# Finer hand-off of the modulated rows to TensorE, merged and dropped semaphores, and revised filler matmuls

A Trainium2 kernel in raw Bass, reviewed for correctness before it was run.

## The reference

~~~python
import jax, jax.numpy as jnp
from jax import lax
import numpy as np
D_MODEL = 1024
BATCH = 1
SEQ = 128
DEPTH = 1
DEC_BATCH = 1
DEC_SEQ = 256
PAST_LEN = 128
GRID_W = 64
ATTN_HEADS = 8
KV_HEADS = 2
HEAD_DIM = 64
ATTN_WIDTH = ATTN_HEADS * HEAD_DIM
KV_WIDTH = KV_HEADS * HEAD_DIM
ROPE_THETA = 10000.0
Q_BLOCK = 128
GLA_HEADS = 4
GLA_DK = 64
GLA_DV = 128
GLA_K_WIDTH = GLA_HEADS * GLA_DK
GLA_V_WIDTH = GLA_HEADS * GLA_DV
GLA_GATE_RANK = 16
GLA_TAU = 16.0
GLA_CHUNK = 64
N_BRANCHES = 2
IN_WIDTHS = (ATTN_WIDTH, KV_WIDTH, KV_WIDTH, GLA_K_WIDTH, GLA_K_WIDTH, GLA_V_WIDTH, GLA_V_WIDTH,
             2 * GLA_GATE_RANK, N_BRANCHES * D_MODEL)
IN_TOTAL = (ATTN_WIDTH + 2 * KV_WIDTH + 2 * GLA_K_WIDTH + 2 * GLA_V_WIDTH
            + 2 * GLA_GATE_RANK + N_BRANCHES * D_MODEL)
N_GROUPS = 4
EXPERTS_PER_GROUP = 8
N_EXPERTS = N_GROUPS * EXPERTS_PER_GROUP
D_EXPERT = 256
TOP_K_INNER = 2
DEEPNORM_ALPHA = (2.0 * DEPTH) ** 0.25
DEEPNORM_BETA = (8.0 * DEPTH) ** -0.25
LN_EPS = 1e-6
RMS_EPS = 1e-6
kernel_name = "hybrid_gqa_gla_hmoe_diffusion_step"
def _ln_f32(x):
    xf = x.astype(jnp.float32)
    mu = jnp.mean(xf, axis=-1, keepdims=True)
    var = jnp.mean(jnp.square(xf - mu), axis=-1, keepdims=True)
    return (xf - mu) * lax.rsqrt(var + LN_EPS)
def ln_plain(x):
    return _ln_f32(x).astype(x.dtype)
def ln_affine(x, g, b):
    return (_ln_f32(x) * g.astype(jnp.float32) + b.astype(jnp.float32)).astype(x.dtype)
def rms_norm(x, g):
    xf = x.astype(jnp.float32)
    y = xf * lax.rsqrt(jnp.mean(jnp.square(xf), axis=-1, keepdims=True) + RMS_EPS)
    return (y * g.astype(jnp.float32)).astype(x.dtype)
def rope_1d(x, pos):
    half = x.shape[-1] // 2
    inv = ROPE_THETA ** (-jnp.arange(half, dtype=jnp.float32) / half)
    ang = pos[:, None] * inv[None, :]
    cos = jnp.cos(ang)[None, :, None, :]
    sin = jnp.sin(ang)[None, :, None, :]
    x1, x2 = x[..., :half], x[..., half:]
    return jnp.concatenate([x1 * cos - x2 * sin, x2 * cos + x1 * sin], axis=-1)
def axial_rope(x):
    n = x.shape[1]
    rows = n // GRID_W
    row = jnp.repeat(jnp.arange(rows, dtype=jnp.float32), GRID_W)
    col = jnp.tile(jnp.arange(GRID_W, dtype=jnp.float32), rows)
    half = HEAD_DIM // 2
    xf = x.astype(jnp.float32)
    out = jnp.concatenate([rope_1d(xf[..., :half], row), rope_1d(xf[..., half:], col)], axis=-1)
    return out.astype(x.dtype)
def block_attention(q, k, v):
    b, s, h, hd = q.shape
    kv = k.shape[2]
    g = h // kv
    nb = s // Q_BLOCK
    kf = k.astype(jnp.float32)
    vf = v.astype(jnp.float32)
    qb = q.astype(jnp.float32).reshape(b, nb, Q_BLOCK, kv, g, hd).transpose(1, 0, 2, 3, 4, 5)
    scale = hd ** -0.5
    def one_block(qblk):
        sc = jnp.einsum('bqkgd,btkd->bkgqt', qblk, kf) * scale
        p = jax.nn.softmax(sc, axis=-1)
        return jnp.einsum('bkgqt,btkd->bqkgd', p, vf)
    ob = lax.map(one_block, qb)
    return ob.transpose(1, 0, 2, 3, 4, 5).reshape(b, s, h * hd).astype(q.dtype)
def gla_chunked(q, k, v, logg, s0):
    b, n, h, dk = q.shape
    dv = v.shape[-1]
    nc = n // GLA_CHUNK
    def chunks(t):
        return t.reshape(b, nc, GLA_CHUNK, h, t.shape[-1]).transpose(1, 0, 3, 2, 4)
    mask = jnp.tril(jnp.ones((GLA_CHUNK, GLA_CHUNK), dtype=bool))
    def step(state, inp):
        qc, kc, vc, gc = inp
        cum = jnp.cumsum(gc, axis=2)
        q_t = qc * jnp.exp(cum)
        k_t = kc * jnp.exp(-cum)
        a = jnp.where(mask, jnp.einsum('bhcd,bhsd->bhcs', q_t, k_t), 0.0)
        o = jnp.einsum('bhcd,bhde->bhce', q_t, state) + jnp.einsum('bhcs,bhse->bhce', a, vc)
        last = cum[:, :, -1:, :]
        new_state = (jnp.exp(last[:, :, 0, :])[..., None] * state
                     + jnp.einsum('bhsd,bhse->bhde', kc * jnp.exp(last - cum), vc))
        return new_state, o
    s_fin, o = lax.scan(step, s0, (chunks(q), chunks(k), chunks(v), chunks(logg)))
    o = o.transpose(1, 0, 3, 2, 4).reshape(b, n, h, dv)
    return o, s_fin
def hier_moe(h, lp):
    b, n, d = h.shape
    t = h.reshape(b * n, d)
    lg = (t @ lp['router_group_w'] + lp['router_group_b']).astype(jnp.float32)
    pg = jax.nn.softmax(lg, axis=-1)
    pg_top, g_idx = lax.top_k(pg, 1)
    le = (t @ lp['router_expert_w'] + lp['router_expert_b']).astype(jnp.float32)
    le = le.reshape(b * n, N_GROUPS, EXPERTS_PER_GROUP)
    le_sel = jnp.einsum('tg,tge->te', jax.nn.one_hot(g_idx[:, 0], N_GROUPS, dtype=jnp.float32), le)
    top_v, top_i = lax.top_k(le_sel, TOP_K_INNER)
    w = jax.nn.softmax(top_v, axis=-1) * pg_top
    e_idx = g_idx * EXPERTS_PER_GROUP + top_i
    comb = jnp.einsum('tk,tke->te', w, jax.nn.one_hot(e_idx, N_EXPERTS, dtype=jnp.float32)).astype(t.dtype)
    y = jnp.zeros_like(t)
    for e in range(N_EXPERTS):
        hid = jax.nn.silu(t @ lp['exp_w_gate'][e]) * (t @ lp['exp_w_up'][e])
        y = y + comb[:, e:e + 1] * (hid @ lp['exp_w_down'][e])
    return y.reshape(b, n, d)
def trunk_layer(x, mod, lp, latent, ctx_k, ctx_v, s0_fwd, s0_bwd):
    b, n, _ = x.shape
    f32 = jnp.float32
    sh1, sc1, g1, sh2, sc2, g2 = jnp.split(mod, 6, axis=-1)
    h = ln_plain(x) * (1 + sc1) + sh1
    offs = [int(o) for o in np.cumsum(IN_WIDTHS)[:-1]]
    q_a, k_a, v_a, q_g, k_g, v_g, r_g, lr, mg = jnp.split(h @ lp['w_in'], offs, axis=-1)
    q_a = rms_norm(q_a.reshape(b, n, ATTN_HEADS, HEAD_DIM), lp['q_norm'])
    k_a = rms_norm(k_a.reshape(b, n, KV_HEADS, HEAD_DIM), lp['k_norm'])
    v_a = v_a.reshape(b, n, KV_HEADS, HEAD_DIM)
    if latent:
        keys = jnp.concatenate([axial_rope(k_a), ctx_k.astype(k_a.dtype)], axis=1)
        vals = jnp.concatenate([v_a, ctx_v.astype(v_a.dtype)], axis=1)
        q_a = axial_rope(q_a)
    else:
        keys, vals = k_a, v_a
    attn = block_attention(q_a, keys, vals)
    qg = q_g.reshape(b, n, GLA_HEADS, GLA_DK).astype(f32) * (GLA_DK ** -0.5)
    kg = k_g.reshape(b, n, GLA_HEADS, GLA_DK).astype(f32)
    vg = v_g.reshape(b, n, GLA_HEADS, GLA_DV).astype(f32)
    z = jnp.einsum('bnjr,jrd->bnjd', lr.reshape(b, n, 2, GLA_GATE_RANK), lp['gla_w_gate']) + lp['gla_b_gate']
    logg = (jax.nn.log_sigmoid(z.astype(f32)) / GLA_TAU).reshape(b, n, 2, GLA_HEADS, GLA_DK)
    o_f, s_f = gla_chunked(qg, kg, vg, logg[:, :, 0], s0_fwd.astype(f32))
    o_b, s_b = gla_chunked(jnp.flip(qg, axis=1), jnp.flip(kg, axis=1), jnp.flip(vg, axis=1),
                           jnp.flip(logg[:, :, 1], axis=1), s0_bwd.astype(f32))
    o = rms_norm(o_f + jnp.flip(o_b, axis=1), lp['gla_norm']).astype(h.dtype).reshape(b, n, GLA_V_WIDTH)
    gla = o * jax.nn.silu(r_g)
    gates = jax.nn.sigmoid(mg.reshape(b, n, N_BRANCHES, D_MODEL))
    merged = gates[:, :, 0] * (attn @ lp['w_br_attn']) + gates[:, :, 1] * (gla @ lp['w_br_gla'])
    x = ln_affine(DEEPNORM_ALPHA * x + g1 * (merged @ lp['w_out']), lp['ln1_g'], lp['ln1_b'])
    h2 = ln_plain(x) * (1 + sc2) + sh2
    x = ln_affine(DEEPNORM_ALPHA * x + g2 * hier_moe(h2, lp), lp['ln2_g'], lp['ln2_b'])
    return x, k_a, v_a, s_f.astype(x.dtype), s_b.astype(x.dtype)
def setup_inputs(seed: int = 0) -> dict:
    key = jax.random.key(seed)
    ks = jax.random.split(key, 32)
    def nrm(k, shape, scale):
        return jax.random.normal(k, shape, jnp.float32) * scale
    D = D_MODEL
    return {
        'x_prompt': nrm(ks[0], (BATCH, SEQ, D), 1.0),
        'x_sample': nrm(ks[1], (DEC_BATCH, DEC_SEQ, D), 1.0),
        'cache_k': nrm(ks[2], (DEC_BATCH, DEPTH, PAST_LEN, KV_HEADS, HEAD_DIM), 1.0),
        'cache_v': nrm(ks[3], (DEC_BATCH, DEPTH, PAST_LEN, KV_HEADS, HEAD_DIM), 1.0),
        'state_gla_fwd': nrm(ks[4], (DEC_BATCH, DEPTH, GLA_HEADS, GLA_DK, GLA_DV), 1.0),
        'state_gla_bwd': nrm(ks[5], (DEC_BATCH, DEPTH, GLA_HEADS, GLA_DK, GLA_DV), 1.0),
        'c': nrm(ks[6], (DEC_BATCH, D), 1.0),
        'c_ctx': nrm(ks[7], (D,), 1.0),
        'w_ada': nrm(ks[8], (DEPTH, D, 6 * D), 0.5 * D ** -0.5),
        'b_ada': nrm(ks[9], (DEPTH, 6 * D), 0.02),
        'w_in': nrm(ks[10], (DEPTH, D, IN_TOTAL), D ** -0.5),
        'q_norm': 1.0 + nrm(ks[11], (DEPTH, HEAD_DIM), 0.02),
        'k_norm': 1.0 + nrm(ks[12], (DEPTH, HEAD_DIM), 0.02),
        'gla_w_gate': nrm(ks[13], (DEPTH, 2, GLA_GATE_RANK, GLA_K_WIDTH), GLA_GATE_RANK ** -0.5),
        'gla_b_gate': nrm(ks[14], (DEPTH, 2, GLA_K_WIDTH), 0.1),
        'gla_norm': 1.0 + nrm(ks[15], (DEPTH, GLA_DV), 0.02),
        'w_br_attn': nrm(ks[16], (DEPTH, ATTN_WIDTH, D), ATTN_WIDTH ** -0.5),
        'w_br_gla': nrm(ks[17], (DEPTH, GLA_V_WIDTH, D), GLA_V_WIDTH ** -0.5),
        'w_out': nrm(ks[18], (DEPTH, D, D), DEEPNORM_BETA * D ** -0.5),
        'ln1_g': 1.0 + nrm(ks[19], (DEPTH, D), 0.02),
        'ln1_b': nrm(ks[20], (DEPTH, D), 0.02),
        'router_group_w': nrm(ks[21], (DEPTH, D, N_GROUPS), D ** -0.5),
        'router_group_b': nrm(ks[22], (DEPTH, N_GROUPS), 0.01),
        'router_expert_w': nrm(ks[23], (DEPTH, D, N_EXPERTS), D ** -0.5),
        'router_expert_b': nrm(ks[24], (DEPTH, N_EXPERTS), 0.01),
        'exp_w_gate': nrm(ks[25], (DEPTH, N_EXPERTS, D, D_EXPERT), D ** -0.5),
        'exp_w_up': nrm(ks[26], (DEPTH, N_EXPERTS, D, D_EXPERT), D ** -0.5),
        'exp_w_down': nrm(ks[27], (DEPTH, N_EXPERTS, D_EXPERT, D), DEEPNORM_BETA * D_EXPERT ** -0.5),
        'ln2_g': 1.0 + nrm(ks[28], (DEPTH, D), 0.02),
        'ln2_b': nrm(ks[29], (DEPTH, D), 0.02),
    }
def reference(x_prompt, x_sample, cache_k, cache_v, state_gla_fwd, state_gla_bwd, c, c_ctx,
              w_ada, b_ada, w_in, q_norm, k_norm, gla_w_gate, gla_b_gate, gla_norm,
              w_br_attn, w_br_gla, w_out, ln1_g, ln1_b, router_group_w, router_group_b,
              router_expert_w, router_expert_b, exp_w_gate, exp_w_up, exp_w_down, ln2_g, ln2_b):
    b_ctx = x_prompt.shape[0]
    zero_state = jnp.zeros((b_ctx, GLA_HEADS, GLA_DK, GLA_DV), jnp.float32)
    x_ctx = x_prompt
    x_lat = x_sample
    ks_new, vs_new, sf_new, sb_new = [], [], [], []
    for l in range(DEPTH):
        lp = {
            'w_in': w_in[l], 'q_norm': q_norm[l], 'k_norm': k_norm[l],
            'gla_w_gate': gla_w_gate[l], 'gla_b_gate': gla_b_gate[l], 'gla_norm': gla_norm[l],
            'w_br_attn': w_br_attn[l], 'w_br_gla': w_br_gla[l], 'w_out': w_out[l],
            'ln1_g': ln1_g[l], 'ln1_b': ln1_b[l],
            'router_group_w': router_group_w[l], 'router_group_b': router_group_b[l],
            'router_expert_w': router_expert_w[l], 'router_expert_b': router_expert_b[l],
            'exp_w_gate': exp_w_gate[l], 'exp_w_up': exp_w_up[l], 'exp_w_down': exp_w_down[l],
            'ln2_g': ln2_g[l], 'ln2_b': ln2_b[l],
        }
        mod_ctx = (jax.nn.silu(c_ctx) @ w_ada[l] + b_ada[l])[None, None, :]
        x_ctx, k_l, v_l, sf_l, sb_l = trunk_layer(x_ctx, mod_ctx, lp, False, None, None, zero_state, zero_state)
        ks_new.append(k_l)
        vs_new.append(v_l)
        sf_new.append(sf_l)
        sb_new.append(sb_l)
        mod_lat = (jax.nn.silu(c) @ w_ada[l] + b_ada[l])[:, None, :]
        x_lat, _, _, _, _ = trunk_layer(x_lat, mod_lat, lp, True, cache_k[:, l], cache_v[:, l],
                                        state_gla_fwd[:, l], state_gla_bwd[:, l])
    new_cache_k = jnp.stack(ks_new, axis=1)
    new_cache_v = jnp.stack(vs_new, axis=1)
    new_state_gla_fwd = jnp.stack(sf_new, axis=1)
    new_state_gla_bwd = jnp.stack(sb_new, axis=1)
    return (x_ctx, x_lat, new_cache_k, new_cache_v, new_state_gla_fwd, new_state_gla_bwd)
_drawn_inputs = setup_inputs
def setup_inputs(seed=0):
    import zlib
    import numpy as np
    out = dict(_drawn_inputs(seed))
    spreads = {}
    factors = {'cache_k': 8.0,
     'cache_v': 8.0,
     'state_gla_fwd': 8.0,
     'state_gla_bwd': 8.0,
     'q_norm': 8.0,
     'k_norm': 9.678,
     'gla_norm': 59.711,
     'ln1_g': 7.746,
     'ln1_b': 8.079,
     'router_group_b': 64.0,
     'router_expert_b': 64.0,
     'ln2_g': 7.449,
     'ln2_b': 8.016,
     'router_group_w': 3.969,
     'router_expert_w': 3.969,
     'exp_w_gate': 3.767,
     'exp_w_up': 3.447,
     'exp_w_down': 3.471}
    for name, (base, spread) in spreads.items():
        noise = np.random.default_rng([zlib.crc32(name.encode()), seed]).standard_normal(out[name].shape)
        drawn = base * np.exp(spread * noise) if base else spread * noise
        out[name] = __import__('jax').numpy.asarray(drawn.astype(out[name].dtype))
    for name, factor in factors.items():
        out[name] = (out[name] * factor).astype(out[name].dtype)
    return out
~~~

## The kernel before

This version passed the check below.

Parts that the change does not touch are left out, as marked.

~~~python
import numpy as np
from contextlib import ExitStack
import concourse.bass as bass
from concourse import mybir
fp32 = mybir.dt.float32
u32 = mybir.dt.uint32
ALU = mybir.AluOpType
ACT = mybir.ActivationFunctionType
AX = mybir.AxisListType
P = 128
D = 1024
KT = D // P
N_LAT, N_CTX, N_PAST = 256, 128, 128
LAT_TILES, TILES = N_LAT // P, (N_LAT + N_CTX) // P
CTX = TILES - 1
TOKENS = TILES * P
HALF = 512
HEADS, KV, HD = 8, 2, 64
GH, DK, DV = 4, 64, 128
PAIRS = GH // 2
CHUNK = 64
RANK = 16
GROUPS, EPG, NE, DE = 4, 8, 32, 256
TOPK = 2
SLOT_ROWS = 64
ROUNDS = TOKENS // SLOT_ROWS
ALPHA = 2.0 ** 0.25
EPS = 1e-6
TAU = 16.0
BIG = 1.0e30
IN_WIDTHS = (HEADS * HD, KV * HD, KV * HD, GH * DK, GH * DK, GH * DV, GH * DV, 2 * RANK, 2 * D)
OFF = [0]
for _w in IN_WIDTHS:
    OFF.append(OFF[-1] + _w)
KVL = 2 * KV * HD + 2 * RANK
CONSTS = dict(ident=P, incl_f=P, incl_b=P, excl_f=P, excl_b=P, before=P, ones=P,
              chunks=2, selcol=2, ropeC=LAT_TILES * HD, ropeS=LAT_TILES * HD,
              iota=NE, iota_rows=P, ids=TOPK * TILES * 2, unused=2 * NE, mhalf=8)
EMPTY = 4096.0
CAT = {}
# ... lines 41 to 44 left out
NCONST = _at
LAST = 2
LAST_TILE = TILES - 1
CHECK = 28
SERIAL = 29
# ... lines 50 to 90 left out
WEIGHTS = ([("ada", 0)]
           + [(x, 0) for x in ("kvl", "gqk", "vg", "q", "rg")] + [("mg", n) for n in range(4)]
           + [("br", n) for n in range(2)])
MGC = 4
PROJ = [(x, n, i) for x, n in WEIGHTS if x in ("kvl", "gqk", "vg", "q", "rg") for i in range(TILES)] \
    + [("mg", n, c) for n in range(4) for c in range(MGC)]
FIRST_MG = 5 * TILES
HEAD_JOBS = [(i, h) for i in (2, 0, 1) for j in range(HEADS // KV) for h in (j, j + HEADS // KV)]
AFTER = {j: [] for j in range(len(PROJ))}
# ... lines 100 to 114 left out
LAG = 2
PAIRED = HEADS // KV
ATT_ORDER = {2: 1, 0: 2, 1: 3}
# ... lines 118 to 126 left out
    AFTER[_j] += [("score", _n) for _n in (2 * _m, 2 * _m + 1) if _n < len(HEAD_JOBS)]
for _n, _j in zip(range(4, 12), (2, 4, 6, 7, 8, 10, 11, 13)):
    AFTER[_j].insert(0, ("ada", _n))
AFTER[8].insert(0, ("rows", 0))
AFTER[14].append(("rows", 1))
for _j, _i in ((14, 2), (17, 0), (20, 1)):
    AFTER[_j] += [("gout2", _i)]
    AFTER[_j + 1] += [("gout3", _i)]
SIG_JOB = FIRST_MG + 12
SIG_BULK = (slice(0, 4), slice(8, 12), slice(4, 8), slice(12, 13))
SIG_READY = [2] * 4 + [4, 5, 6, 7]
STEPS = [x for j in range(len(PROJ)) for x in AFTER[j]]
FILL_START = 6
FILL_CUM = (1, 0, 0)
FILL_NORM, FILL_ROUTER, FILL_RANK = 4, 6, 1
class Banks:
    def __init__(self, ring, banks, full, read, jobs, uses, known=None):
        self.at = dict(known or {})
        for n, job in enumerate(jobs):
            b = ring[n % len(ring)]
            self.at[job] = (banks[b], full[b], read[b], uses[b])
            uses[b] += 1
    def bank(self, *job):
        return self.at[job][0]
    def claim(self, pe, *job):
        bank, _, read, k = self.at[job]
        if k:
            pe.wait_ge(read, k)
        return bank
    def filled(self, ins, *job):
        ins.then_inc(self.at[job][1], 1)
# ... lines 158 to 165 left out
HALVED = ("kvl", "gqk")
# ... lines 167 to 197 left out
WO_COLS = {(n, i): slice(n * HALF, (n + 1) * HALF) for i in range(TILES) for n in range(2)}
# ... lines 199 to 202 left out
FIRST_SLOTS = 1
def program(nc, T):
    ctx = ExitStack()
    with ctx:
        def sb(name, shape, dt=fp32):
            return ctx.enter_context(nc.sbuf_tensor(name, shape, dt))
        def sem(name):
            return ctx.enter_context(nc.semaphore(name))
# ... lines 211 to 237 left out
        W = sb("W", [P, 2, KT * HALF])
        X = sb("X", [P, 24576])
# ... lines 240 to 259 left out
        E = carve(3, 2, GH * DK)
# ... lines 261 to 266 left out
        A = carve(2, GH, P)
# ... lines 268 to 298 left out
        SLOTW = 3 * KT * DE
        Wflat = W[:, :, :].rearrange("p a b -> p (a b)")
        eslot = [X[:, s * SLOTW:(s + 1) * SLOTW] for s in range(3)] + [Wflat[:, 0:SLOTW]]
        NSLOT = len(eslot)
        OVER = 2
        NY = 2
        KD = KT * DE
# ... lines 306 to 308 left out
        PARTED = NSLOT + 1
# ... lines 310 to 314 left out
        NBUF = len(ebuf)
# ... lines 316 to 324 left out
        G = y0[:, 0:NSLOT * HALF].rearrange("p (b n) -> p b n", b=NSLOT)
# ... lines 326 to 368 left out
        h2_d = nc.dram_tensor("h2_rows", [TOKENS * 2, HALF], fp32).ap()
        mod_d = nc.dram_tensor("modulation_rows", [2, 8 * HALF], fp32).ap()
        yp_d = nc.dram_tensor("pair_rows", [TOPK * TOKENS * 2, HALF], fp32).ap()
        banks = [ctx.enter_context(nc.psum_tensor(f"bank{i}", [P, HALF], fp32)) for i in range(8)]
        full = [sem(f"bank{i}_full") for i in range(8)]
        read = [sem(f"bank{i}_read") for i in range(8)]
        uses = [0] * 8
        first = Banks(list(first_jobs().values()), banks, full, read, list(first_jobs()), uses)
        main = Banks((0, 1), banks, full, read, main_jobs(), uses, first.at)
        last = Banks((0, 1, 4, 5), banks, full, read, last_jobs(), uses)
        expert0 = Banks((1,), banks, full, read, [("rows",)], uses)
        side = Banks((2, 7, 3), banks, full, read, side_jobs(), uses, first.at)
        outb = [banks[4], banks[5], banks[6]]
        gub = [banks[5], banks[2]]
        acc = [[banks[0], banks[3]], [banks[4], banks[7]], [banks[5], banks[2]]]
        S = {n: sem(n) for n in (
            "consts_in cond_in params_in states_in zeros_set cond_exp cond_silu x_normed pow_asked "
            "pow_done dve_step small_in kprepped qk_decayed at_masked intra_done gla_full gla_read "
            "negmax_ready q_ready pv_done att_ready p_ready gated merged_ready mg_sig ln1_in h2_ready "
            "h2_stored exp_asked exp_done ln2_in both_ready rank_ready zeros_g lexp logg_ready "
            "onehot_ready tables_full idx_ready xTe_full xTe_ready gu_full silu_ready hid_ready hT_full "
            "hT_ready y_full y_ready moe_done ctx_out out_ready out_done table_step z_ready added "
            "settled mod_stored mod_in gate2_in slots_done round_done weights_asked weights_full "
            "w_step cleared zeros_y tok_in sel_ready alpha_ready acc_full gate_in up_in ctx_added").split()}
        x_in = [sem(f"x_in{i}") for i in range(TILES)]
        xr_in = [sem(f"xr_in{i}") for i in range(TILES)]
        fin_in = [sem(f"fin_in{i}") for i in range(TILES)]
        w_in = [sem(f"w_in{j}") for j in range(2)]
        w_free = [sem(f"w_free{j}") for j in range(2)]
        early_in = {n: sem(f"early_in{n}") for n in (1, 2, 3)}
        ada_in = [sem(f"ada_in{b}") for b in range(3)]
        half_in = {kind: sem(f"half_in_{kind}") for kind in HALVED}
        h_ready = [sem(f"h_ready{g}") for g in range(2)]
        wout_in = [sem(f"wout_in{j}") for j in range(2)]
        b_in = [sem(f"b_in{j}") for j in range(4)]
        ew_in = [sem(f"ew_in{j}") for j in range(len(ebuf))]
        ed_in = [sem(f"ed_in{j}") for j in range(len(ebuf))]
        O = {n: sem(f"over_{n}") for n in (
            "xTe_full xTe_ready gu_full silu_ready hid_ready hT_full hT_ready y_full y_ready gw_step idx_ready "
# ... lines 408 to 410 left out
        WJ = {w: j for j, w in enumerate(WEIGHTS)}
# ... lines 412 to 440 left out
        SENT = NE - LAST
# ... lines 442 to 451 left out
        def _(sp):
            sp.dma_start(cst[:, :], T["consts"][:, 0:NCONST]).then_inc(S["consts_in"], 16)
            def small_loads():
                sp.wait_ge(S["zeros_set"], 5)
                sp.wait_ge(S["zeros_g"], 3)
                for dst, src in ((qnorm, T["q_norm"]), (knorm, T["k_norm"]), (gnorm, T["gla_norm"]),
                                 (zbias, T["gla_b_gate"].rearrange("a j n -> a (j n)"))):
                    sp.dma_start(dst[:, :], src.to_broadcast([P, dst.shape[1]])).then_inc(S["params_in"], 16)
                sp.dma_start(rbias[:, 0:GROUPS], T["router_group_b"].to_broadcast([P, GROUPS])).then_inc(S["params_in"], 16)
                sp.dma_start(rbias[:, GROUPS:GROUPS + NE], T["router_expert_b"].to_broadcast([P, NE]))\
                    .then_inc(S["params_in"], 16)
                sp.dma_start(wrouter[:, :, 0:GROUPS], T["router_group_w"][0].rearrange("(p k) n -> p k n", k=KT))\
                    .then_inc(S["params_in"], 16)
                sp.dma_start(wrouter[:, :, GROUPS:GROUPS + NE], T["router_expert_w"][0].rearrange("(p k) n -> p k n", k=KT))\
                    .then_inc(S["small_in"], 16)
# ... lines 467 to 493 left out
            for j, (kind, n) in enumerate(WEIGHTS):
# ... lines 495 to 514 left out
                else:
# ... lines 516 to 519 left out
                    sp.dma_start(w[:, 1], T["w_br_gla"][0].rearrange("(k p) n -> p k n", p=P)[:, :, cols])\
                        .then_inc(w_in[j % 2], 16)
            sp.wait_ge(S["att_ready"], TILES)
            side.wait_read(sp, "gT", 1)
            sp.wait_ge(S["ctx_out"], 16 * 6)
# ... lines 525 to 535 left out
            load_part(sp, "exp_w_gate", 0, PARTED, PARTED, ew_in[PARTED])
            sp.wait_ge(S["merged_ready"], KT)
            load_part(sp, "exp_w_up", 1, PARTED, PARTED, ew_in[PARTED])
            for n in range(3):
# ... lines 540 to 542 left out
            load_down(sp, 2, 2, ed_in[2])
            sp.wait_ge(S["h2_ready"], TILES)
            load_gate_up(sp, 4, 4, ew_in[4])
            load_down(sp, 4, 4, ed_in[4])
# ... lines 547 to 550 left out
            for j in range(2):
                sp.dma_start(early_gate[j], gate6[:, 4 * j:4 * j + 4, :]).then_inc(S["gate_in"], 16)
            def refill_down(n):
                if n >= NBUF:
                    sp.wait_ge(S["y_full"], n - NBUF + 1)
                load_down(sp, n, n % NBUF, ed_in[n % NBUF])
            for n in range(NBUF, NE):
# ... lines 558 to 567 left out
                if n == NBUF:
                    sp.dma_start(tokr, T["consts"][:, NCONST:]).then_inc(S["tok_in"], 16)
                if n != NBUF + 1:
                    refill_down(n - 1 if NBUF < n <= SERIAL else n)
            def again(r):
                sp.wait_ge(S["round_done"], r)
                settle(sp)
                with sp.Fori(0, NE) as it:
# ... lines 576 to 594 left out
        def _(pool):
# ... lines 596 to 637 left out
            for i in range(TILES):
                power(1)
                power(1)
                pool.wait_ge(S["h2_ready"], i + 1)
                pool.dma_start(h2_d[i * 2 * P:(i + 1) * 2 * P, :].rearrange("(p h) n -> p (h n)", h=2), xr(i))\
                    .then_inc(S["h2_stored"], 16)
# ... lines 644 to 648 left out
            def scatter_rows(n, landed):
                pool.indirect_dma_start(yp_d, bass.IndirectOffsetOnAxis(ap=sidx[:, n:n + 1], axis=0),
                                        Yo[:, n % NY, :], None,
                                        bounds_check=2 * TOPK * TOKENS - 1, oob_is_err=False)\
                    .then_inc(landed, 16)
            nc.gpsimd.memset(Yo[:, 0:NY, :], 0.0).then_inc(S["zeros_y"], 1)
            pool.wait_ge(S["idx_ready"], 1)
            for n in range(1, NSLOT):
                gather_rows(n)
            pool.wait_ge(S["zeros_y"], 1)
            pool.wait_ge(S["idx_ready"], 2)
            for n in range(SENT, NE):
# ... lines 661 to 697 left out
            for s in range(NY):
                pool.wait_ge(scattered[s], SENT // NY * 16)
            pool.wait_ge(S["cleared"], 16 * LAST)
            pool.sem_inc(S["moe_done"], 1)
            pool.wait_ge(fin_in[CTX], 32)
            nc.gpsimd.tensor_tensor(fin(CTX, 0), fin(CTX, 0), fin(CTX, 1), ALU.add).then_inc(S["ctx_added"], 1)
            for i in range(TILES):
                power(1)
        @block.vector
        def _(dve):
            V = nc.vector
# ... lines 709 to 732 left out
                return V.bn_stats(stats[:, g, :], src[:, g * HALF:(g + 1) * HALF])
            def norm_affine(src, dst, gain, shift, have_stats=0, halves=None):
                if not have_stats:
                    half_stats(src, 0)
                    step(half_stats(src, 1))
                chunks = have_stats or 2
                step(V.bn_aggr(mv[:, :], stats[:, 0:chunks, :].rearrange("p a b -> p (a b)")))
                ask_power(ss[:, 0:1], mv[:, 1:2], 1.0, EPS)
                step(V.scalar_tensor_tensor(dst, src, mv[:, 0:1], gain, ALU.subtract, ALU.mult))
                dve.wait_ge(S["pow_done"], powers[0])
                if halves is not None:
                    half = lambda a, o: a.rearrange("p (q o c) -> p o q c", o=2, c=4)[:, o]
                    for o in range(2):
                        ins = V.scalar_tensor_tensor(halves[:, o], half(dst, o), rstd[:, 0:1], half(shift, o),
                                                     ALU.mult, ALU.add)
                    return ins
                return V.scalar_tensor_tensor(dst, dst, rstd[:, 0:1], shift, ALU.mult, ALU.add)
            def per_head(src, h):
                return src.rearrange("p (h d) -> p h d", h=h)
            def rms(src, h, w, scale, shift, gain):
                n = h * w
                step(V.tensor_tensor(t1[:, 0:n], src, src, ALU.mult))
                step(V.tensor_reduce(ss[:, 0:h], per_head(t1[:, 0:n], h), AX.X, ALU.add))
                power(ss[:, 0:h], ss[:, 0:h], scale, shift)
                step(V.tensor_tensor(per_head(src, h), per_head(src, h),
                                     rstd[:, 0:h].unsqueeze(2).to_broadcast([P, h, w]), ALU.mult))
                return V.tensor_tensor(per_head(src, h), per_head(src, h),
                                       gain.unsqueeze(1).to_broadcast([P, h, w]), ALU.mult)
            def rope(src, h, i):
                n, w4 = h * HD, HD // 4
                C = const("ropeC", i * HD, (i + 1) * HD).unsqueeze(1).to_broadcast([P, h, HD])
# ... lines 764 to 771 left out
            def modulation(n):
# ... lines 773 to 775 left out
                if n == 11:
                    dve.wait_ge(S["mod_stored"], 16 * 4)
                ins = V.tensor_tensor(part[:, n % 4, :], bank[:, :], bias, ALU.add)
                main.was_read(ins, "ada", n)
# ... lines 780 to 811 left out
            modulate(1)
            dve.wait_ge(S["params_in"], 16 * 7)
            for kind, a in STEPS:
                if kind == "ada":
# ... lines 816 to 905 left out
                elif kind == "score":
# ... lines 907 to 911 left out
                    V.tensor_reduce(negmax[:, a % 3:a % 3 + 1], bank[:, 0:w], AX.X, ALU.max, negate=True)\
                        .then_inc(S["negmax_ready"], 1)
                    if a % 2 == 1:
                        for n in (a - 1, a):
# ... lines 916 to 918 left out
                            V.tensor_scalar(Pr[:, n % 4, 0:w], Pr[:, n % 4, 0:w], rden[:, i, hn:hn + 1], None, ALU.mult)\
                                .then_inc(S["p_ready"], 1)
                elif kind == "pT":
                    i, h = HEAD_JOBS[a]
                    w = 3 * P if i < LAT_TILES else P
                    bank = side.wait_full(dve, "pT", a)
                    if a >= 4:
                        dve.wait_ge(S["pv_done"], a // 2 - 1)
                    elif a == 0:
                        dve.wait_ge(S["mod_stored"], 16 * 8)
                    ins = V.tensor_copy(PTr[:, a % 4, 0:w], bank[:, 0:w])
                    side.was_read(ins, "pT", a)
            for c in range(KT):
                dve.wait_ge(S["mg_sig"], SIG_READY[c])
                for m in range(2):
                    gate = mgs[:, m * KT + c, :]
# ... lines 935 to 940 left out
            for i in range(TILES):
                chunk = HALF if i < LAST_TILE else HALF // 2
                for n in range(2 if i < LAST_TILE else 3):
                    cols = WO_COLS[n, i]
                    dve.wait_ge(S["mod_in"], 16 * 6)
                    bank = last.wait_full(dve, "wo", n, i)
                    ins = V.tensor_tensor(x1(i)[:, cols], bank[:, 0:cols.stop - cols.start], g1b[:, stream(i), cols],
                                          ALU.mult)
                    last.was_read(ins, "wo", n, i)
                    last.wait_read(dve, "wo", n, i)
                    dve.wait_ge(xr_in[i], 16)
                    step(V.scalar_tensor_tensor(x1(i)[:, cols], xr(i)[:, cols], ALPHA, x1(i)[:, cols],
                                                ALU.mult, ALU.add))
                    for c in range(cols.start, cols.stop, chunk):
                        ins = V.bn_stats(stats[:, c // chunk, :], x1(i)[:, c:c + chunk])
                    step(ins)
                dve.wait_ge(S["ln1_in"], 32)
                step(norm_affine(x1(i), x1(i), ln1(0), ln1(1), have_stats=D // chunk))
                normed = Y1[:, 0, 0, :]
                tell(norm_affine(x1(i), normed, sc2b[:, stream(i), :], sh2b[:, stream(i), :], halves=h2_halves(i)),
                     "h2_ready")
            bank = last.wait_full(dve, "router")
            ins = V.tensor_tensor(logit[:, :, :],
                                  bank[:, 0:TILES * (GROUPS + NE)].rearrange("p (i n) -> p i n", i=TILES),
                                  rbias[:, :].unsqueeze(1).to_broadcast([P, TILES, GROUPS + NE]), ALU.add)
            last.was_read(ins, "router")
            last.wait_read(dve, "router")
            def wide(a, n):
                return a.unsqueeze(2).to_broadcast([P, TILES, n])
            def ramp(n):
                return const("iota", 0, n).unsqueeze(1).to_broadcast([P, TILES, n])
            def first_of(values, best, tmp, out, n):
                step(V.tensor_tensor(tmp, values, wide(best, n), ALU.is_equal))
# ... lines 974 to 1011 left out
            def tables(r):
                if not isinstance(r, int):
                    dve.wait_ge(S["round_done"], r)
                for j in range(TOPK * TILES):
                    ins = V.tensor_scalar(Rk[j], const("iota_rows"), rkj[:, j:j + 1], None, ALU.is_equal)
# ... lines 1017 to 1025 left out
            def row_weights(r):
                lat, ctx = (wl, wc) if isinstance(r, int) else (wlo, wco)
                V.tensor_scalar(ctx[:, :], banks[4][:, NE:2 * NE], 2.0 * N_LAT, None, ALU.is_ge).then_inc(S["w_step"], 1)
                dve.wait_ge(S["w_step"], 3 * r + 1)
                V.tensor_tensor(ctx[:, :], ctx[:, :], banks[4][:, 2 * NE:3 * NE], ALU.mult).then_inc(S["w_step"], 1)
                dve.wait_ge(S["w_step"], 3 * r + 2)
                V.tensor_tensor(lat[:, :], banks[4][:, 2 * NE:3 * NE], ctx[:, :], ALU.subtract).then_inc(S["w_step"], 1)
                dve.wait_ge(S["w_step"], 3 * r + 3)
            tables(0)
            step(V.tensor_copy(gf[:, :], banks[4][:, NE:2 * NE]))
# ... lines 1036 to 1045 left out
            tell(V.tensor_tensor(idrw, ohj, wk[:, :, :].rearrange("p k i -> p (k i)").unsqueeze(2)
                                 .to_broadcast([P, TOPK * TILES, NE]), ALU.mult), "weights_asked")
            dve.wait_ge(S["weights_full"], 1)
            row_weights(0)
            def gate_times_up(n):
# ... lines 1051 to 1060 left out
            def evict(n):
                dve.wait_ge(S["y_full"], n + 1)
                if n < NY:
                    dve.wait_ge(S["cleared"], 16 * LAST)
                else:
                    dve.wait_ge(scattered[n % NY], (n // NY) * 16)
# ... lines 1067 to 1070 left out
            def experts(r):
# ... lines 1072 to 1074 left out
                with dve.Fori(0, NE) as it:
# ... lines 1076 to 1092 left out
                    settle(dve)
            dve.wait_ge(S["gate2_in"], 16 * 4)
            gate_times_up(0)
            for n in range(NE):
# ... lines 1097 to 1107 left out
                if n == NBUF:
                    dve.wait_ge(S["tok_in"], 16)
                    for e in range(LAST):
                        ins = V.tensor_scalar(sel[e], tokr, gf[:, SENT + e:SENT + e + 1], None, ALU.is_equal)
                    ins.then_inc(S["sel_ready"], 1)
                    V.tensor_scalar(alphaI, ident, ALPHA, None, ALU.mult).then_inc(S["alpha_ready"], 1)
            add_pair(1)
            dve.wait_ge(S["ln2_in"], 32)
            for i in range(TILES):
                f = fin(i, 0)
                dve.wait_ge(S["acc_full"], i + 1)
                for h in range(2):
                    ins = V.bn_stats(stats[:, h, :], acc[i][h][:, :])
# ... lines 1121 to 1137 left out
        def _(act):
            A_ = nc.scalar.activation
# ... lines 1140 to 1181 left out
            for j, (kind, n, i) in enumerate(PROJ):
                evict_projection(j)
                for what, a in AFTER[j]:
# ... lines 1185 to 1226 left out
                    elif what == "score":
                        ti, h = HEAD_JOBS[a]
                        w = 3 * P if ti < LAT_TILES else P
                        act.wait_ge(S["negmax_ready"], a + 1)
                        if a >= 4:
                            side.wait_full(act, "pT", a - 4)
# ... lines 1233 to 1236 left out
                    elif what == "aout":
                        act.wait_ge(S["pv_done"], PAIRED * ATT_ORDER[a])
                        A_(attnT[:, a].rearrange("p k t -> p (k t)"), outb[a][:, :], ACT.Copy).then_inc(S["att_ready"], 1)
                if j == SIG_JOB:
                    for m in (j - 1, j):
                        main.wait_read(act, "proj", *PROJ[m])
                    for done in SIG_BULK:
                        m = mgs[:, done, :]
                        A_(m, m, ACT.Sigmoid).then_inc(S["mg_sig"], 1)
                for what, a in AFTER[j]:
                    if what == "rows":
                        side.wait_read(act, "rows", a)
                        for r in range(4):
                            n4 = 4 * a + r
                            act.dma_start(mod_d[:, n4 * HALF:(n4 + 1) * HALF], part[32 * r:32 * r + 2, 3, :])\
                                .then_inc(S["mod_stored"], 16)
                    elif what == "ada":
                        main.wait_full(act, "ada", a)
                        for h in (2 * a - 5, 2 * a - 4):
                            if h < 16:
                                ada_half(h)
                        if a + 2 < 12:
                            main.wait_read(act, "ada", a)
                            bias_rows(a + 2)
            act.wait_ge(S["pv_done"], len(HEAD_JOBS) // 2)
            act.wait_ge(S["gated"], TILES)
            act.wait_ge(S["mod_stored"], 16 * 8)
            for dst, n in ((g1b, 4), (sc2b, 8), (sh2b, 6)):
                for st in range(2):
                    act.dma_start(dst[:, st, :], mod_d[st:st + 1, (n - 4) * HALF:(n - 2) * HALF].to_broadcast([P, D]))\
                        .then_inc(S["mod_in"], 16)
            for j in range(2):
                act.dma_start(ln1(j), (T["ln1_g"], T["ln1_b"])[j].to_broadcast([P, D])).then_inc(S["ln1_in"], 16)
            main.wait_full(act, "br", KT - 1, 1)
            for t in range(TILES):
                src = T["x_sample"][0, t * P:(t + 1) * P, :] if t < LAT_TILES else T["x_prompt"][0]
                act.dma_start(xr(t), src).then_inc(xr_in[t], 16)
            for i in range(TILES):
                for g in range(2):
                    bank = side.wait_full(act, "hT", i, g)
                    side.was_read(A_(h2T[:, i, 4 * g:4 * g + 4, :].rearrange("p k t -> p (k t)"), bank[:, :], ACT.Copy),
                                  "hT", i, g)
            act.wait_ge(S["h2_ready"], TILES)
            for o in range(2):
                for st in range(2):
                    act.dma_start(g2r[o * SLOT_ROWS:(o + 1) * SLOT_ROWS, st, :],
                                  mod_d[st:st + 1, (6 + o) * HALF:(7 + o) * HALF].to_broadcast([SLOT_ROWS, HALF]))\
                        .then_inc(S["gate2_in"], 16)
            act.wait_ge(S["exp_asked"], 1)
            A_(gtmp[:, :, :], gtmp[:, :, :], ACT.Exp).then_inc(S["exp_done"], 1)
# ... lines 1287 to 1303 left out
            for n in range(NE):
# ... lines 1305 to 1308 left out
                if n == NE - 2:
                    for j in range(2):
                        act.dma_start(ln2(j), (T["ln2_g"], T["ln2_b"])[j].to_broadcast([P, D])).then_inc(S["ln2_in"], 16)
                if n + 1 < NE:
                    act.wait_ge(S["xTe_full"], n + 2)
# ... lines 1314 to 1319 left out
        def _(pe):
# ... lines 1321 to 1327 left out
            def modulation(n):
# ... lines 1329 to 1336 left out
                for g in range(2):
# ... lines 1338 to 1343 left out
                    for j in range(4):
                        ins = mm(bank[32 * j:32 * j + 32, :], csil[:, 4 * g + j, :], wg[:, j, :], start=g == 0, stop=g == 1,
                                 skip_group_check=True)
                main.filled(ins, "ada", n)
                if n == 0:
                    main.wait_full(pe, "ada", n)
                    used(pe.nop(), "ada", n)
            def columns(bank, at, n):
                main.wait_read(pe, "ada", n)
                for j in range(4):
                    ins = mm(bank[:, at + 2 * j:at + 2 * j + 2], part[:, n % 4, j * P:(j + 1) * P], const("selcol"),
                             start=True, stop=True)
                return ins
            def keep_busy(count):
                for _ in range(count):
                    mm(banks[6][:, :], ident, cst[:, 0:HALF], start=True, stop=True)
            def x_transposes(i):
                pe.wait_ge(S["x_normed"], i + 1)
                for g in range(2):
                    bank = side.claim(pe, "xT", i, g)
                    for j in range(4):
                        k = 4 * g + j
                        ins = tp(bank[:, j * P:(j + 1) * P], x[:, i, k * P:(k + 1) * P], ident)
                    side.filled(ins, "xT", i, g)
            def project_half(kind, i, g):
                if g == 0:
                    pe.wait_ge(half_in[kind], 32 if kind == "kvl" else 16)
                    bank = main.claim(pe, "proj", kind, 0, i)
                else:
                    weights(kind, 0)
                    bank = main.bank("proj", kind, 0, i)
# ... lines 1375 to 1473 left out
            for j, (kind, n, i) in enumerate(PROJ):
# ... lines 1475 to 1480 left out
                for what, a in AFTER[j]:
# ... lines 1482 to 1541 left out
                    elif what == "qT":
                        pe.wait_ge(S["q_ready"], a + 1)
                        four(("qT", a), lambda jj: q[:, a, jj * P:(jj + 1) * P])
                    elif what == "gT":
                        pe.wait_ge(S["gated"], gla_order[a])
                        four(("gT", a), lambda jj: rg[:, a, jj * P:(jj + 1) * P])
                    elif what == "score":
# ... lines 1549 to 1558 left out
                    elif what == "pT":
                        ti, h = HEAD_JOBS[a]
                        pe.wait_ge(S["p_ready"], a + 1)
                        bank = side.claim(pe, "pT", a)
                        for c in range(3 if ti < LAT_TILES else 1):
                            ins = tp(bank[:, c * P:(c + 1) * P], Pr[:, a % 4, c * P:(c + 1) * P], ident)
                        side.filled(ins, "pT", a)
                    elif what == "pv":
# ... lines 1567 to 1572 left out
                        for c, v in enumerate(vals):
                            for kv in range(KV):
                                rows = slice(kv * HD, (kv + 1) * HD)
                                ins = mm(outb[ti][rows, h * P:(h + 1) * P], v[:, rows],
                                         PTr[:, (2 * a + kv) % 4, c * P:(c + 1) * P],
                                         start=c == 0, stop=c == len(vals) - 1, skip_group_check=True)
                        ins.then_inc(S["pv_done"], 1)
            for c in range(KT):
                w = weights("br", c // 4).rearrange("p (m k n) -> p m k n", m=2, k=4)
                if c == 0:
                    pe.wait_ge(S["att_ready"], TILES)
                    for i in range(TILES):
                        side.wait_read(pe, "gT", i)
# ... lines 1586 to 1590 left out
                    main.filled(ins, "br", c, m)
                if c % 4 == 3:
                    main.wait_full(pe, "br", c, 1)
                    used(pe.nop(), "br", c // 4)
            for (n, i), cols in WO_COLS.items():
                h = cols.start // HALF
                at, width = cols.start - h * HALF, cols.stop - cols.start
                pe.wait_ge(wout_in[h], 16)
                w = wout[h].rearrange("p (k n) -> p k n", k=KT)
                bank = last.claim(pe, "wo", n, i)
                for k in range(KT):
                    pe.wait_ge(S["merged_ready"], k + 1)
                    ins = mm(bank[:, 0:width], mT[:, i, k, :], w[:, k, at:at + width], start=k == 0, stop=k == KT - 1)
                last.filled(ins, "wo", n, i)
            def second_transposes(i):
                pe.wait_ge(S["h2_ready"], i + 1)
                for g in range(2):
                    four(("hT", i, g), lambda jj: h2_pick(i, 4 * g + jj))
            for i in range(TILES):
                if i == TILES - 1:
                    keep_busy(FILL_NORM)
                second_transposes(i)
                if i == 0:
                    bank = last.claim(pe, "router")
                for g in range(2):
                    side.wait_read(pe, "hT", i, g)
                    for k in range(4 * g, 4 * g + 4):
                        ins = mm(bank[:, i * (GROUPS + NE):(i + 1) * (GROUPS + NE)], h2T[:, i, k, :],
                                 wrouter[:, k, :], start=k == 0, stop=k == KT - 1, skip_group_check=True)
            last.filled(ins, "router")
            keep_busy(FILL_ROUTER)
            pe.wait_ge(S["both_ready"], 1)
            bank = side.claim(pe, "rank")
# ... lines 1624 to 1705 left out
            def next_gate_up(n):
                if n < NE - 1:
                    pe.wait_ge(ew_in[n % NBUF], gate_up_target(n))
                if n == NBUF:
                    pe.wait_ge(S["gate_in"], 32)
                pe.wait_ge(S["xTe_ready"], n + 1)
                if n >= 2:
# ... lines 1713 to 1715 left out
            def hidden(n):
                pe.wait_ge(S["hid_ready"], n + 1)
                if n:
                    pe.wait_ge(S["hT_ready"], n)
                tp(banks[1][:, 0:P], hid, ident).then_inc(S["hT_full"], 1)
            def next_down(n):
                pe.wait_ge(ed_in[n % NBUF], 16 * (n // NBUF + 1))
# ... lines 1723 to 1733 left out
            def experts(r):
# ... lines 1735 to 1740 left out
                with pe.Fori(0, NE) as it:
# ... lines 1742 to 1751 left out
                    settle(pe)
                    tp(banks[1][:, 0:P], hido, ident).then_inc(O["hT_full"], 1)
                    pe.wait_ge(O["hT_ready"], done)
                    settle(pe)
                    pe.wait_ge(O["d_in"], 16 * done)
                    settle(pe)
                    down(ebuf[OVER][1], O["y_full"], hidTo)
                    pe.wait_ge(O["y_ready"], done)
                    settle(pe)
            index_tables(0)
            next_tokens(0)
            next_gate_up(0)
            pe.wait_ge(S["weights_asked"], 1)
            weight_table().then_inc(S["weights_full"], 1)
            side.wait_read(pe, "rank")
            side.wait_read(pe, "count")
            for n in range(NE):
                if n == CHECK:
                    overflow(pe, experts)
                    pe.nop().then_inc(S["slots_done"], 1)
                    pe.wait_ge(S["sel_ready"], 1)
                    pe.wait_ge(S["alpha_ready"], 1)
                    residual(0, 1)
                if 0 < n < SERIAL:
                    next_gate_up(n + 1)
                if n == NE - 1:
                    pe.wait_ge(S["y_ready"], NE - 1)
                    for h in range(2):
                        add_rows(0, 0, h)
                hidden(n)
                if n == 0:
                    next_tokens(1)
                elif n + 2 < NE:
                    next_tokens(n + 2)
                if n == CHECK:
                    residual(1, 0)
                elif n == CHECK + 1:
                    residual(1, 1)
                elif n == SENT:
                    pe.wait_ge(S["xTe_ready"], NE)
                    residual(0, 0)
                elif n == SENT + 1:
                    residual(2, 1)
                next_down(n)
                if (n == 0 or n >= SERIAL) and n + 1 < NE:
# ... lines 1797 to 1799 left out
            for i in range(TILES):
# ... lines 1801 to 1807 left out
                else:
                    pe.wait_ge(S["ctx_added"], 1)
                for h in range(2):
                    mm(acc[i][h][:, :], ident, fin(i, 0)[:, h * HALF:(h + 1) * HALF], start=False, stop=False,
# ... lines 1812 to 1814 left out
                for h in range(2):
                    ins = add_rows(1, i, h)
                ins.then_inc(S["acc_full"], 1)
_INS = ["x_prompt", "x_sample", "cache_k", "cache_v", "state_gla_fwd", "state_gla_bwd", "c", "c_ctx", "w_ada",
        "b_ada", "w_in", "q_norm", "k_norm", "gla_w_gate", "gla_b_gate", "gla_norm", "w_br_attn", "w_br_gla",
        "w_out", "ln1_g", "ln1_b", "router_group_w", "router_group_b", "router_expert_w", "router_expert_b",
        "exp_w_gate", "exp_w_up", "exp_w_down", "ln2_g", "ln2_b"]
_OUTS = [("o_prompt", (1, N_CTX, D)), ("o_sample", (1, N_LAT, D)), ("o_k", (1, 1, N_CTX, KV, HD)),
         ("o_v", (1, 1, N_CTX, KV, HD)), ("o_sf", (1, 1, GH, DK, DV)), ("o_sb", (1, 1, GH, DK, DV))]
def kernel(**inputs):
# ... lines 1825 to 1829 left out
    tensors = {n: nc.dram_tensor(n, a.shape, fp32, kind="ExternalInput").ap() for n, a in arrays.items()}
    for n, shape in _OUTS:
        tensors[n] = nc.dram_tensor(n, shape, fp32, kind="ExternalOutput").ap()
# ... lines 1833 to 1836 left out
~~~

## The change

The change lets TensorE start transposing the first half of a modulated token tile while VectorE is still producing the second half, using a new `first_half` semaphore. It puts one filler matmul before the first expert's hidden transpose so the PE clock stays warm. Filler matmuls now stream the identity four times over instead of the first 512 constant columns. The `ln1_in` loads are counted on `params_in`, and `slots_done` is removed.

~~~diff
--- before.py
+++ after.py
@@ -138,8 +138,9 @@
 STEPS = [x for j in range(len(PROJ)) for x in AFTER[j]]
 FILL_START = 6
 FILL_CUM = (1, 0, 0)
 FILL_NORM, FILL_ROUTER, FILL_RANK = 4, 6, 1
+FILL_HIDDEN = 1
 class Banks:
     def __init__(self, ring, banks, full, read, jobs, uses, known=None):
         self.at = dict(known or {})
         for n, job in enumerate(jobs):
@@ -383,14 +384,14 @@
         acc = [[banks[0], banks[3]], [banks[4], banks[7]], [banks[5], banks[2]]]
         S = {n: sem(n) for n in (
             "consts_in cond_in params_in states_in zeros_set cond_exp cond_silu x_normed pow_asked "
             "pow_done dve_step small_in kprepped qk_decayed at_masked intra_done gla_full gla_read "
-            "negmax_ready q_ready pv_done att_ready p_ready gated merged_ready mg_sig ln1_in h2_ready "
+            "negmax_ready q_ready pv_done att_ready p_ready gated merged_ready mg_sig h2_ready "
             "h2_stored exp_asked exp_done ln2_in both_ready rank_ready zeros_g lexp logg_ready "
             "onehot_ready tables_full idx_ready xTe_full xTe_ready gu_full silu_ready hid_ready hT_full "
             "hT_ready y_full y_ready moe_done ctx_out out_ready out_done table_step z_ready added "
-            "settled mod_stored mod_in gate2_in slots_done round_done weights_asked weights_full "
-            "w_step cleared zeros_y tok_in sel_ready alpha_ready acc_full gate_in up_in ctx_added").split()}
+            "settled mod_stored mod_in gate2_in round_done weights_asked weights_full "
+            "w_step cleared first_half zeros_y tok_in sel_ready alpha_ready acc_full gate_in up_in ctx_added").split()}
         x_in = [sem(f"x_in{i}") for i in range(TILES)]
         xr_in = [sem(f"xr_in{i}") for i in range(TILES)]
         fin_in = [sem(f"fin_in{i}") for i in range(TILES)]
         w_in = [sem(f"w_in{j}") for j in range(2)]
@@ -744,8 +745,10 @@
                     half = lambda a, o: a.rearrange("p (q o c) -> p o q c", o=2, c=4)[:, o]
                     for o in range(2):
                         ins = V.scalar_tensor_tensor(halves[:, o], half(dst, o), rstd[:, 0:1], half(shift, o),
                                                      ALU.mult, ALU.add)
+                        if o == 0:
+                            ins.then_inc(S["first_half"], 1)
                     return ins
                 return V.scalar_tensor_tensor(dst, dst, rstd[:, 0:1], shift, ALU.mult, ALU.add)
             def per_head(src, h):
                 return src.rearrange("p (h d) -> p h d", h=h)
@@ -953,9 +956,9 @@
                                                 ALU.mult, ALU.add))
                     for c in range(cols.start, cols.stop, chunk):
                         ins = V.bn_stats(stats[:, c // chunk, :], x1(i)[:, c:c + chunk])
                     step(ins)
-                dve.wait_ge(S["ln1_in"], 32)
+                dve.wait_ge(S["params_in"], 16 * 9)
                 step(norm_affine(x1(i), x1(i), ln1(0), ln1(1), have_stats=D // chunk))
                 normed = Y1[:, 0, 0, :]
                 tell(norm_affine(x1(i), normed, sc2b[:, stream(i), :], sh2b[:, stream(i), :], halves=h2_halves(i)),
                      "h2_ready")
@@ -1265,9 +1268,9 @@
                 for st in range(2):
                     act.dma_start(dst[:, st, :], mod_d[st:st + 1, (n - 4) * HALF:(n - 2) * HALF].to_broadcast([P, D]))\
                         .then_inc(S["mod_in"], 16)
             for j in range(2):
-                act.dma_start(ln1(j), (T["ln1_g"], T["ln1_b"])[j].to_broadcast([P, D])).then_inc(S["ln1_in"], 16)
+                act.dma_start(ln1(j), (T["ln1_g"], T["ln1_b"])[j].to_broadcast([P, D])).then_inc(S["params_in"], 16)
             main.wait_full(act, "br", KT - 1, 1)
             for t in range(TILES):
                 src = T["x_sample"][0, t * P:(t + 1) * P, :] if t < LAT_TILES else T["x_prompt"][0]
                 act.dma_start(xr(t), src).then_inc(xr_in[t], 16)
@@ -1355,9 +1358,9 @@
                              start=True, stop=True)
                 return ins
             def keep_busy(count):
                 for _ in range(count):
-                    mm(banks[6][:, :], ident, cst[:, 0:HALF], start=True, stop=True)
+                    mm(banks[6][:, :], ident, ident.unsqueeze(1).to_broadcast([P, HALF // P, P]), start=True, stop=True)
             def x_transposes(i):
                 pe.wait_ge(S["x_normed"], i + 1)
                 for g in range(2):
                     bank = side.claim(pe, "xT", i, g)
@@ -1602,10 +1605,10 @@
                     pe.wait_ge(S["merged_ready"], k + 1)
                     ins = mm(bank[:, 0:width], mT[:, i, k, :], w[:, k, at:at + width], start=k == 0, stop=k == KT - 1)
                 last.filled(ins, "wo", n, i)
             def second_transposes(i):
-                pe.wait_ge(S["h2_ready"], i + 1)
                 for g in range(2):
+                    pe.wait_ge(S[("first_half", "h2_ready")[g]], i + 1)
                     four(("hT", i, g), lambda jj: h2_pick(i, 4 * g + jj))
             for i in range(TILES):
                 if i == TILES - 1:
                     keep_busy(FILL_NORM)
@@ -1767,9 +1770,8 @@
             side.wait_read(pe, "count")
             for n in range(NE):
                 if n == CHECK:
                     overflow(pe, experts)
-                    pe.nop().then_inc(S["slots_done"], 1)
                     pe.wait_ge(S["sel_ready"], 1)
                     pe.wait_ge(S["alpha_ready"], 1)
                     residual(0, 1)
                 if 0 < n < SERIAL:
@@ -1777,8 +1779,10 @@
                 if n == NE - 1:
                     pe.wait_ge(S["y_ready"], NE - 1)
                     for h in range(2):
                         add_rows(0, 0, h)
+                if n == 0:
+                    keep_busy(FILL_HIDDEN)
                 hidden(n)
                 if n == 0:
                     next_tokens(1)
                 elif n + 2 < NE:
~~~

## The check

The check is the build for the chip, then a run in the instruction-level simulator with its race detector on. The run must end, and the outputs must be finite and agree with the reference within bounds. The ways it can end:

A. it passes
B. a data race: two accesses to the same memory (SBUF, PSUM or DRAM) that nothing orders, a PSUM bank conflict among them
C. a semaphore race: a wait that different increments can meet, or an increment or clear that is not ordered with a wait and can change what the wait sees
D. deadlock or hang: instructions wait on each other for ever, whether the build finds the cycle, the simulator stops, or the run times out
E. NaN or inf turns up in an output or on the way
F. wrong values: finite, but they differ from the reference by more than the check allows
G. a read of memory that was never written or still holds another tile's data, or an access out of bounds
H. the build refuses the kernel: no space, an operand or instruction that the hardware rules do not allow, or a check of the builder such as low-precision accumulation
I. the chip stops the program with an error

## The review, before the run

**Half-tile hand-off (most risk).** `norm_affine(..., halves=h2_halves(i))` issues two `scalar_tensor_tensor` instructions in its `halves` branch. The first now carries `ins.then_inc(S["first_half"], 1)`; the second still carries `h2_ready` through `tell`. The `halves` branch runs once per tile, so `first_half` reaches 1, 2, 3, and the waits are `i + 1` for i = 0, 1, 2. The increment sits on the producing instruction, so it fires when that instruction completes.

Does group g = 0 read only half 0? The lambda `"p (q o c) -> p o q c", o=2, c=4` sends column 8q + 4o + c to half o. The router weights are laid out `"(p k) n -> p k n"` with KT = 8, so k = 4o + c. Group g transposes k = 4g..4g+3, which is exactly half g.

Pool stores `xr(i)` with `"(p h) n -> p (h n)"`, so each half should be a contiguous 512-column block. PE reading columns 0..511 and DVE writing 512..1023 are then disjoint. The definitions of `h2_halves` and `h2_pick` are not shown, but this layout fits the router weights and the row store.

**Effects after the earlier start.** ACT now copies `h2T[:, i, 0:4]` possibly while DVE writes half 1 of tile i. That DVE instruction reads `normed`, `rstd` and `sh2b`. For tiles 0 and 1, the old code already overlapped the ACT copy with the next tile's use of `normed`, `rstd`, `sc2b` and `sh2b`. Storage shared with `h2T[:, 2]` alone would be newly exposed. All `wo` matmuls precede these transposes in PE order, so a reuse of `mT` would be safe.

PSUM banks for `hT` are still claimed through `four`, by read counts. The router matmuls come after g = 1's `h2_ready` wait and after `side.wait_read(pe, "hT", i, g)`.

**`params_in`.** SP increments it by 16 for four parameter loads, two `rbias` loads and one `wrouter` load, which makes 7 × 16 = 112. That agrees with the existing `wait_ge(S["params_in"], 16 * 7)`.

ACT adds two `ln1` loads, giving 144 = 16·9, the new wait. The wait needs every increment, so no partial mix can satisfy it.

ACT issues those loads after `wait_ge(S["gated"], TILES)`, and gating depends on DVE work behind the 112 wait. The late increments therefore cannot satisfy the early wait.

**Removed names.** `ln1_in` has no remaining use in the visible text. The only visible `slots_done` use was `pe.nop().then_inc(...)`. With no visible wait on `slots_done`, this sequencer nop orders no matmul data, and the real waits on `sel_ready` and `alpha_ready` stay. The semaphore count falls by one.

**Filler matmul and bank 6.** The final accumulators are banks 0, 3, 4, 7, 5, 2. The hidden transpose uses bank 1, gate/up uses 5 and 2, and the tables use 4. Bank 6 is left, apparently for expert output.

At n = 0, `keep_busy(FILL_HIDDEN)` precedes `next_down(0)` on the same engine, so no `y_full` has been signalled and no reader of expert output can be active. The attention read of bank 6 finished before `att_ready` reached TILES, which PE waited for. Earlier fills already write this bank after that point. The filler is `start=True, stop=True`, and no accumulation group is open there at n = 0.

**Operand.** `ident.unsqueeze(1).to_broadcast([P, HALF // P, P])` gives 4 × 128 = 512 moving elements for 512 outputs, with a zero step on a read only. It touches only `ident`, which later transposes still need intact, so it is no less safe than reading `incl_f`, `incl_b` and `excl_f` would be. The one builder question is a 3-D moving operand against a 2-D output. `attnT` is tiled `[P, TILES, 4, P]`, so the branch matmuls probably stream a strided 3-D operand already.

**Numerics and hangs.** No arithmetic changes, filler results are discarded, and each new wait has an unconditional earlier producer.

Least trust: the ACT writes into `h2T` that can now start before `h2_ready`, because its storage is hidden.

Chances: A 87%, B 5%, C 2%, D 1%, E 0.5%, F 1%, G 0.5%, H 2.5%, I 0.5%.

Forecast: A.

## The result

The version passed the check.

## An earlier try

An earlier version of this change failed with a data race:

~~~text
RaceCondition: Single-core race (core 0)
WRITE(cst) without proper synchronization with prior op READ(cst) which is PE instruction #972, but this WRITE is only synchronized with PE instructions through #965. The current op is SDMA packets on HWDGE queue of SP (qSPDynamicHW) engines 0,1,2,3,4,5,6,7,8,9,10,11,12,13,14,15 (#66 on engine 0).
Prior Instruction I-4217 :  PE Matmult wait:S[bank3_read]>=38 out=[dt.float32@bank6_set:[[512, 128], [1, 512]]] in=[dt.float32@cst_set:[[1400, 128], [1, 512]], dt.float32@cst_set:[[1400, 128], [1, 128]]] start_tensor_calc=True stop_tensor_calc=True tile_size=(128, 128) tile_position=(0, 0) 
Current Instruction I-143 :  SP DMACopy out=[dt.float32@cst_set+128:[[1400, 128], [1, 384]]] in=[dt.float32@consts_set+1400:[[1784, 128], [1, 384]]] queue=qSPDynamicHW mode=Copy oob_is_err=True cce_op=AluOpType.bypass single_packet=False ant_dge_precooked=True  update:S[tok_in]+=16
~~~

From that version to this one:

~~~diff
--- before.py
+++ after.py
@@ -1353,19 +1353,19 @@
                     used(pe.nop(), "ada", n)
             def columns(bank, at, n):
                 main.wait_read(pe, "ada", n)
                 for j in range(4):
                     ins = mm(bank[:, at + 2 * j:at + 2 * j + 2], part[:, n % 4, j * P:(j + 1) * P], const("selcol"),
                              start=True, stop=True)
                 return ins
             def keep_busy(count):
                 for _ in range(count):
-                    mm(banks[6][:, :], ident, cst[:, 0:HALF], start=True, stop=True)
+                    mm(banks[6][:, :], ident, ident.unsqueeze(1).to_broadcast([P, HALF // P, P]), start=True, stop=True)
             def x_transposes(i):
                 pe.wait_ge(S["x_normed"], i + 1)
                 for g in range(2):
                     bank = side.claim(pe, "xT", i, g)
                     for j in range(4):
                         k = 4 * g + j
                         ins = tp(bank[:, j * P:(j + 1) * P], x[:, i, k * P:(k + 1) * P], ident)
                     side.filled(ins, "xT", i, g)
             def project_half(kind, i, g):
~~~

## Which parts matter

Each of these was run through the same check:

- the change without its part at lines 1359 to 1608 (from `mm(banks[6][:, :], ident, cst[:, 0:HALF], start=True, stop=True)`) of the kernel before: failed with a data race ("RaceCondition: Single-core race (core 0) / WRITE(cst) without proper synchronization with prior op READ(cst) which is PE instruction #972, but this WRITE is only synchronized with PE instructions through #965. The current op is SDMA packets on HWDGE queue of SP (qSPDynamicHW) engines 0,1,2,3,4,5,6,7,8,9,10,11,12,13,14,15 (#66 on engine 0). / Prior Instruction I-4214 :  PE Matmult wait:S[bank3_read]>=38 out=[dt.float32@bank6_set:[[512, 128], [1, 512]]] in=[dt.float32@cst_set:[[1400, 128], [1, 512]], dt.float32@cst_set:[[1400, 128], [1, 128]]] start_tensor")

## Why

**The filler operand decides the result.** `FILL_HIDDEN` puts a filler matmul on PE inside the expert loop, where the printed code of the kernel before has none. The earlier try kept the old operand `cst[:, 0:HALF]` and failed with a data race. The printed difference from that try to this version is the operand alone, so changing it turned the failure into a pass.

The report names the writer. It is an SP DMA into `cst` from column 128, 384 columns wide, that updates `S[tok_in]`. That is `sp.dma_start(tokr, T["consts"][:, NCONST:])`, issued when `n == NBUF`. So `tokr` occupies columns 128 to 511 of `cst`. The widths in `CONSTS` add up to 1400, which matches the source offset, and the listed order puts `incl_f`, `incl_b` and `excl_f` in those columns.

The old operand covered columns 0 to 511, so it overlapped all 384 columns of the write. The new operand, `ident.unsqueeze(1).to_broadcast([P, HALF // P, P])`, reads columns 0 to 127 only. No ordering was added; the overlap was removed.

**Why the earlier fillers were safe with the old operand.** The kernel before passed with it. The DMA is ordered after PE instructions through #965, and the racing read is #972. That read carries a wait on `bank3_read`, and bank 3 belongs to the `side` ring. This fits the filler that follows `side.wait_read(pe, "count")` just before the loop. That identification is an inference.

In that SP trip the DMA precedes `refill_down(...)`, which for this trip waits for `y_full` at 1. That increment follows the new filler in PE order, so a DMA placed after it should also be ordered (not run).

**The run with a part left out.** It removed the hunks from line 1359 to line 1608, which takes out both the new operand and the earlier `hT` transposes. It raced on the same DMA at PE #972. The race therefore does not depend on the finer `first_half` wait.

**Half-tile hand-off.** The first `scalar_tensor_tensor` of the `halves` branch increments `first_half`, and PE waits `S[("first_half", "h2_ready")[g]]` at `i + 1`. Three tiles give 1, 2, 3 on each semaphore. Group 0 reads half 0, as far as the visible layouts and the clean run show (`h2_pick` is not printed), and group 1 still waits for `h2_ready`. Waiting on `first_half` for both groups would let PE read half 1 while DVE writes it (not run).

**Merged semaphore.** `params_in` gets 7 × 16 = 112 from SP and 2 × 16 = 32 from ACT, and the new wait is 16 × 9 = 144. ACT issues its two loads after `act.wait_ge(S["gated"], TILES)`, late enough not to help satisfy the earlier wait for 112. Moving them ahead of every ACT wait that depends on work behind the 112 wait could let the 112 be met by a mixture of loads (not run).

**Removed names.** `S` is a dictionary built from the listed names, so a remaining use of `S["ln1_in"]` or `S["slots_done"]` would raise an error while the program is built. The pass shows that none remains on the paths built.

**Bank 6.** At `n == 0` the filler precedes `next_down(0)` on the same engine, and the attention reads of `outb` ended before `att_ready` reached `TILES`. The race detector raised nothing there.

**Not settled.** The runs do not identify PE #965, do not test the half-tile hand-off alone, and do not show any speed gained.

## On a chip

The simulator pass does not show whether one extra filler keeps the PE clock up. The Trainium skill's "TensorE: Matmul & The Clock Gate" says the clock follows a free-running activity window of about 3.4 µs, so the effect can vary from run to run; no timing is shown here.

## The review in hindsight

The forecast of A was right, and the counts for `first_half` and `params_in` hold as worked out. The step that closed the decisive place was "It touches only `ident`, which later transposes still need intact". That is why no later load lands under the new filler.

That step was right; what was underplayed is its weight. The review went on to call the operand "no less safe than reading `incl_f`, `incl_b` and `excl_f` would be" and treated it mainly as a builder question about a 3-D operand. In fact it separates a pass from a race once the new filler stands at `n == 0` in the expert loop. The visible line `sp.dma_start(tokr, T["consts"][:, NCONST:])` was a cue to ask where `tokr` lies. Its placement is in lines left out, so the overlap itself could not be read off.

"Least trust" went to the ACT writes into `h2T`; the passing run reported no race there.

## What to carry to other kernels

A filler instruction whose result is thrown away is still a reader of its operands. When such an instruction is added later in a kernel, check whether its operand's storage is reloaded by then, and exactly how far the reloading DMA's waits reach in the reader's engine order. An operand outside every region that is rewritten avoids this read hazard without a new wait; the bank that the filler writes needs its own check. When loads move onto a shared semaphore, check the new total and also that the late increments cannot meet an earlier wait.
